# A change to a kernel

A Trainium2 kernel in raw Bass. Each change is traced through the code before it is run; then its result is given, and at the end why.

## The inputs

From the reference program:

~~~python
D_MODEL = 1024
BATCH = 1
SEQ = 512
DEPTH = 4
DEC_BATCH = 1
DEC_SEQ = 32
PAST_LEN = 256
CHUNK = 64
EPS = 1e-6
NEG_INF = -1e30
MIXER_PATTERN = ('gla', 'band_attn', 'rglru')
GLA_HEADS = 4
GLA_DK = D_MODEL // 2 // GLA_HEADS
GLA_DV = D_MODEL // GLA_HEADS
GLA_GATE_RANK = 16
GLA_GATE_TAU = 16.0
GLA_IN = 2 * GLA_HEADS * GLA_DK + 2 * GLA_HEADS * GLA_DV
ATT_HEADS = 16
ATT_DH = D_MODEL // ATT_HEADS
ATT_PREV_CHUNKS = 8
ATT_BAND = ATT_PREV_CHUNKS * CHUNK
ATT_MAX_REL = 128
LRU_WIDTH = ((4 * D_MODEL // 3 + 255) // 256) * 256
LRU_BLOCKS = 16
LRU_BLOCK = LRU_WIDTH // LRU_BLOCKS
CONV_WIDTH = 4
LRU_C = 8.0
D_FF = ((8 * D_MODEL // 3 + 255) // 256) * 256
kernel_name = 'hybrid_streaming_encoder_step'
~~~

## The kernel

This version passes the check below. Parts that the changes do not touch are left out, as marked.

~~~python
from contextlib import ExitStack
import concourse.bass as bass
from concourse import mybir
F32 = mybir.dt.float32
F32R = mybir.dt.float32r
U32 = mybir.dt.uint32
ALU = mybir.AluOpType
ACT = mybir.ActivationFunctionType
AX = mybir.AxisListType
ds = bass.ds
P = 128
D_MODEL, SEQ, DEC_SEQ, PAST = 1024, 512, 32, 256
TOK = SEQ + DEC_SEQ
HALF = TOK // 2
XT = D_MODEL // P
EPS = 1e-6
NEG_INF = -1e30
GLA_HEADS, GLA_DK, GLA_DV, GATE_RANK, GATE_TAU = 4, 128, 256, 16, 16.0
GATE_ROWS = 6 * GATE_RANK
CHUNK = 64
NCHUNK = SEQ // P
QT = SEQ // P
VT = GLA_DV // P
ATT_HEADS, ATT_DH, MAX_REL = 16, 64, 128
PAIRS = ATT_HEADS // 2
REL = 2 * MAX_REL + 1
BT_ROW = SEQ + P
CT = PAST // P
# ... lines 29 to 36 stand in the diff
LT = LRU_W // P
GT = 3
NGROUP = LT // GT
CPAD = CONV_W - 1
GATE_TILES = [[(0, 0), (1, 0)], [(0, 1), (1, 1), (2, 1)], [(1, 2), (2, 2)]]
GATE_LIST = [t for row in GATE_TILES for t in row]
GATE_SIDE = {(1, 0): (slice(0, 64), slice(0, 128)), (0, 1): (slice(96, 128), slice(0, 64)),
# ... lines 44 to 65 left out
LRU_ORDER = {lru_x(n): (1, n) for n in range(LT)} | {lru_g(n): (0, n) for n in range(LT)}
# ... lines 67 to 69 left out
KMAX = 12
KQ = XT // 2
# ... lines 72 to 75 left out
VEC_A = [("l0_norm_mix", XT), ("l0_norm_ffn", XT), ("l1_norm_mix", XT), ("l1_norm_ffn", XT),
# ... lines 77 to 79 left out
VEC_B = [("l2_lru_conv_b", LT), ("l2_lru_b_rgate", LT), ("l2_lru_b_igate", LT), ("l2_lru_lambda", LT),
         ("state_l2_h", LT), ("l2_lru_conv_w", CONV_W * LT)]
VEC_C = [("state_l2_conv", CPAD * LT)]
def columns(vectors):
    at, out = 0, {}
# ... lines 85 to 88 left out
COL_A, ROWS_A = columns(VEC_A)
# ... lines 90 to 95 left out
    at, base = 0, {}
# ... lines 97 to 107 left out
        for hf in range(2):
# ... lines 109 to 116 left out
def encoder_step(nc, d, o, layers=4):
# ... lines 118 to 130 left out
    with ctx:
        def sb(name, shape, dt=F32, c=ctx):
            return c.enter_context(nc.sbuf_tensor(name, shape, dt))
        def sem(name):
            return ctx.enter_context(nc.semaphore(name))
        x = sb("x", [P, XT, TOK])
        xg_hi = sb("xg_hi", [P, XT, TOK], F32R)
        xg_lo = sb("xg_lo", [P, XT, TOK], F32R)
        raws = sb("raw", [P, 2 * KMAX, P])
        raw = [raws[:, s * KMAX:(s + 1) * KMAX, :] for s in range(2)]
        w_his, w_los = sb("w_hi", [P, 2 * KMAX + KQ, P], F32R), sb("w_lo", [P, 2 * KMAX + KQ, P], F32R)
        w_hi, w_lo = ([t[:, s * (KMAX + KQ):s * (KMAX + KQ) + KMAX, :] for s in range(2)] for t in (w_his, w_los))
# ... lines 143 to 145 left out
        eps = sb("eps", [P, 1])
        vec_a = sb("vec_a", [P, ROWS_A])
# ... lines 148 to 151 left out
        rms5 = sb("rms5", [P, QT + 1])
        row_sq = sb("row_sq", [P, QT + 1])
        inv5 = sb("inv5", [P, QT + 1])
        rstd = sb("rstd", [P, TOK])
# ... lines 156 to 164 left out
            with ExitStack() as c:
                return make(lambda name, shape, dt=F32: sb(name, shape, dt, c))
# ... lines 167 to 174 stand in the diff
                xq = [sb(f"ffn_xq{n}", [P, 4, HALF], F32, c) for n in range(2)]
                sb("ffn_front1", [P, FH - 4, TOK], F32, c)
                tq = [sb(f"ffn_tq{n}", [P, 4, HALF], F32, c) for n in range(2)]
            b = dict(h_hi=a("h_hi", [P, FH, TOK], F32R), h_lo=a("h_lo", [P, FH, TOK], F32R), y=a("ffn_y", [P, 4, HALF]),
                     t_hi=a("ffn_t_hi", [P, 4, KQ, HALF], F32R), t_lo=a("ffn_t_lo", [P, 4, KQ, HALF], F32R),
                     raw_b=a("ffn_raw_b", [P, 2 * XT, P]), s=a("ffn_w_sums", [P, 4 * KQ, P]), xq=xq, tq=tq)
# ... lines 181 to 228 left out
        ST, FF, GL, AT, LR, EN = (with_region(m) for m in
                                  (make_start, make_ffn, make_gla, make_att, make_lru, make_end))
        slot = [ctx.enter_context(nc.psum_tensor(f"slot{s}", [P, 2, 512], F32)) for s in range(2)]
        aux = [ctx.enter_context(nc.psum_tensor(f"aux{i}", [P, 2, 512], F32)) for i in range(2)]
        A0, A1, A2, A3 = (aux[i // 2][:, i % 2, :] for i in range(4))
        def halves(ap):
            return ap.rearrange("p (a n) -> p a n", a=2)
# ... lines 236 to 244 stand in the diff
        s_mid, s_bm = sem("gla_mid"), sem("gla_b_from_mid")
        s_hi, s_lo, s_mm, s_free = sem("w_hi"), sem("w_lo"), sem("block_done"), sem("block_read")
        s_xt, s_x0, s_xhi, s_xlo = sem("x_turned"), sem("x_start"), sem("xg_hi"), sem("xg_lo")
        s_xsq, s_xad, s_sq = sem("x_square"), sem("square_added"), sem("squares_summed")
        s_st1, s_rms, s_inv, s_st2, s_rstd = (sem(n) for n in ("mean_mm", "rms", "inv_rms", "inv_spread", "inv_ready"))
        s_sg, s_h, s_hhi, s_hlo = sem("ffn_silu"), sem("ffn_h"), sem("h_hi"), sem("h_lo")
        s_rawb, s_ws, s_wh, s_wl, s_pr = (sem("seven_" + n) for n in ("raw_b_in", "w_sums", "w_hi", "w_lo", "product"))
        s_out7, s_dcp, s_tact, s_tdve, s_xd = sem("seven_summed"), sem("seven_d_b_copied"), sem("t_act"), sem("t_dve"), sem("x_from_scaled")
        s_wb, s_gm, s_z, s_abs, s_exp, s_ln, s_mn, s_g, s_b, s_e, s_df, s_ekd = (sem("gla_" + n) for n in (
            "gate_b_in", "gate_mm", "z", "abs", "exp", "ln", "min", "g", "cumsum", "exps", "diff", "exp_kd"))
        s_qe, s_ke, s_kd, s_vtm, s_vte, s_kdm, s_kde, s_atm, s_ate, s_um, s_s, s_om, s_oe, s_sil = (sem("gla_" + n) for n in (
# ... lines 256 to 262 stand in the diff
        s_kc = [sem(f"att_cache_in{c}") for c in range(2)]
        s_btm, s_tm, s_te, s_kvo, s_sm, s_sc, s_p, s_iv, s_pn, s_ptm, s_pte, s_pvm, s_ahi, s_alo = (
            sem("att_" + n) for n in ("bias_masked", "turned", "turned_read", "kv_out", "score_mm",
                                      "score", "prob", "inv_sum", "prob_normed", "prob_turned", "prob_read",
                                      "pv_mm", "y_hi", "y_lo"))
        s_qkh, s_qkl = sem("att_qk_hi"), sem("att_qk_lo")
        s_last, s_lastx = sem("att_last_pair_mm"), sem("att_last_pair_added")
# ... lines 270 to 289 left out
        def turn_bank(t, e):
            return (A3, A2)[e] if t in (2, 3) else A3[:, e * TURN_W[t]:(e + 1) * TURN_W[t]]
        def item(t):
            return (ALL, (t + 1) * P) if t < QT else (SAMPLE, PAST + DEC_SEQ)
        def heads_at(n):
            return [(h, n - GLA_STEPS * h) for h in range(GLA_HEADS) if 0 <= n - GLA_STEPS * h < 3 * GLA_STEPS]
# ... lines 296 to 301 stand in the diff
        def gate_slots(g):
            return {0: (50, 52, 57, 60, 62, 65), NGROUP - 1: (50, 53, 55, 57)}.get(g, (50, 54, 57, 59))
        def gate_bank(g, part, t):
            return aux[part % 2 if t == 1 or not g else t // 2]
        OUTER_BANK = (A1, A2, A3, A1, A0)
# ... lines 307 to 309 left out
        def w3(name):
            return d[name].rearrange("(k p) n -> p k n", p=P)
        def gain(name, m):
            return vec_a[:, ds(m + COL_A[name], 1)]
# ... lines 314 to 348 left out
        def w_raw(at):
            if s_buf[at] == "B":
                return FF["raw_b"], 0, KQ
            return (raws, 0, KMAX) if pair_at(*at) % 2 == 0 else (raws, KMAX, 0)
        def raw4(at, n):
            r, _, rest = w_raw(at)
            return tiles4(r, rest + n * KQ)
        def raw_apart(at):
            r, _, rest = w_raw(at)
# ... lines 358 to 367 stand in the diff
            return at.broadcast_to([P, XT, 3, GATE_RANK])
# ... lines 369 to 380 stand in the diff
                        sp.dma_start(ST["vec_rows"][at:at + rows, v, :], src.rearrange(form, p=P)).then_inc(s_vec, 16)
                        at += rows
# ... lines 383 to 408 left out
            for i in range(layers):
                pre, kind = f"l{i}_", MIXERS[i]
                b0 = base[i, "mix_in"]
                if kind == "gla":
# ... lines 413 to 418 left out
                    def load_state(h):
                        if h:
                            sp.wait_ge(s_om, 2 * (h + 4 * gl))
                        sp.dma_start(s_in[:, :], d[f"state_l{i}_gla"][0, h, :, :]).then_inc(s_sin, 16)
                    def store_states(h):
                        sp.wait_ge(s_s, (h + (4 * gl + 1)) * (NCHUNK + 1))
                        for n, src in zip((2, 3) if gl == 0 else (12, 13), (GL["s"][:, NCHUNK - 1, :], GL["s_out"][:, :])):
                            sp.dma_start(o[n][0, h, :, :], src).then_inc(s_sout, 16)
                    for n in range(1, GLA_BLOCKS):
                        if n < R0:
                            h, j = (n - 1) // 4, (n - 1) % 4
# ... lines 430 to 439 stand in the diff
                            store_states(h)
                            if h < GLA_HEADS - 1:
                                load_state(h + 1)
                elif kind == "att":
                    w = w3(pre + "att_w_qkv")
                    wo_att = w3(pre + "att_w_out")
# ... lines 446 to 460 left out
                    def load_part(n):
# ... lines 462 to 464 left out
                        elif n == 3 * PAIRS + EARLY:
# ... lines 466 to 470 left out
                            load(b0 + n, (b0 + n) % 2, wo_att[:, 0:kt, at:at + P], kt)
# ... lines 472 to 478 stand in the diff
                    for n in range(4, 3 * PAIRS + len(ATT_OUT)):
# ... lines 480 to 484 left out
                else:
                    w = w3(pre + "lru_w_in")
                    for n in range(LRU_BLOCKS):
                        part, tile = LRU_ORDER[n]
# ... lines 489 to 536 left out
            sp.dma_start(y_rows[:, 2:3, :], EN["rows"][:, 2:3, :]).then_inc(s_yo, 16)
            sp.wait_ge(s_ya, 1)
            sp.dma_start(y_rows[:, 3:4, :], EN["rows"][:, 3:4, :]).then_inc(s_yo, 16)
            sp.wait_ge(s_yd, 2)
            sp.dma_start(o[1][0], EN["rows"][SAMPLE, QT, :]).then_inc(s_yo, 16)
            sp.wait_ge(s_yd, 3)
            sp.dma_start(y_rows[:, 0:1, :], EN["rows"][:, 0:1, :]).then_inc(s_yo, 16)
# ... lines 544 to 550 stand in the diff
                if kt is None:
                    return
                act.wait_ge(s_raw[par], (b - par) * 8 + (16 + raw_off[par]))
                if not (isinstance(b, int) and b < 2):
                    act.wait_ge(s_mm, b - 1)
                if kt == "low":
                    act.activation(low_part(par, 0), low_raw(par), ACT.Copy).then_inc(s_hi, 1)
                else:
                    act.activation(w_hi[par][:, 0:kt, :], raw[par][:, 0:kt, :], ACT.Copy).then_inc(s_hi, 1)
            def xg_split(m, norm):
                act.activation(one(xg_hi, m), one(x, m), ACT.Copy, scale=gain(norm, m)).then_inc(s_xhi, 1)
            def x_square(k, m, par, first=False):
# ... lines 563 to 571 left out
                elif m > 2:
                    act.wait_ge(s_xad, m - 2)
                act.activation(sq_x[par][:, :], one(x, m), ACT.Square).then_inc(s_xsq, 1)
            def stat(k):
# ... lines 576 to 619 stand in the diff
                act.wait_ge(s_vc, 4)
# ... lines 621 to 623 left out
                act.activation(lam_t[0][:, :], lam_t[0][:, :], ACT.Exp, scale=-1.0).then_inc(s_le, 1)
            def gla(i, b0):
# ... lines 626 to 677 left out
                def head_rms(h):
# ... lines 679 to 681 left out
                    act.activation(GL["inv"][:, 0:SEQ], A0[:, :], ACT.Sqrt, bias=eps[:, 0:1])
                    act.activation(GL["inv"][:, SEQ:TOK], A1[:, 0:DEC_SEQ], ACT.Sqrt, bias=eps[:, 0:1]).then_inc(s_hrt, 1)
# ... lines 684 to 686 left out
                def y_split(m):
# ... lines 688 to 694 stand in the diff
                    if n == 35:
                        kd_rows(h)
                    if n in (38, 40):
                        v_rows(h, (38, 40).index(n))
                    if n in (58, 62):
                        o_read(h, (58, 62).index(n))
                    if n == 67:
                        head_rms(h)
                if b0:
# ... lines 704 to 713 stand in the diff
                        split(b0 + b + 1, (b0 + b + 1) % 2, XT)
# ... lines 715 to 722 left out
            def attention(i, b0):
                def probs(j, t):
                    z, (rows, w) = j * ITEMS + t, item(t)
                    for e in range(2):
# ... lines 727 to 730 left out
                        act.activation(AT["p"][r][rows, 0:w], AT["sc"][e][rows, 0:w], ACT.Exp, bias=AT["nmax"][rows, r:r + 1],
                                       scale=-1.0, accum_out=AT["tot"][rows, r:r + 1]).then_inc(s_p, 1)
# ... lines 733 to 827 left out
            def lru(i, b0):
# ... lines 829 to 840 left out
                def sigmoids(g, part):
                    w, tiles = gate_parts(g)[part]
# ... lines 843 to 1028 left out
            def t_x(i, q):
# ... lines 1030 to 1035 left out
                act.activation(xq[:, 2:4, :].rearrange("p a n -> p (a n)"), one(x, q + KQ), ACT.Copy,
                               scale=gain(norm, q + KQ)).then_inc(s_tact, 1)
# ... lines 1038 to 1097 left out
            for c, (cols, tiles) in enumerate(END_PARTS):
# ... lines 1099 to 1103 left out
                act.activation(EN["xf"][1][:, cols], one(x, XT - 1, cols), ACT.Copy,
                               scale=gain("final_norm", XT - 1)).then_inc(s_exf, 1)
                act.wait_ge(s_est, c + 1)
                act.activation(rms5[:, tiles[0]:tiles[-1] + 1], A2[:, 480 + tiles[0]:481 + tiles[-1]], ACT.Sqrt,
                               bias=eps[:, 0:1]).then_inc(s_erms, 1)
                act.wait_ge(s_einv, c + 1)
                act.activation(EN["rows"][:, t, 0:END_LAST], EN["rows"][:, t, 0:END_LAST], ACT.Copy, scale=inv5[:, t:t + 1])
                act.wait_ge(s_etn, c + 1)
                act.activation(EN["rows"][:, t, END_LAST:], END_AT[t], ACT.Copy,
                               scale=inv5[:, t:t + 1]).then_inc(s_ya, 1)
            act.wait_ge(s_ya, 2)
# ... lines 1115 to 1122 stand in the diff
            dve.memset(chunk_go[:, :], 1.0).then_inc(s_vk, 1)
            dve.wait_ge(s_vk, 2)
            dve.memset(chunk_go[:, 0:TOK:CHUNK], 0.0)
            dve.memset(eps[:, :], EPS).then_inc(s_vk, 1)
            def split(b, par, kt):
                if kt is None:
                    return
                dve.wait_ge(s_hi, b + 1)
                if kt == "low":
                    dve.tensor_tensor(low_part(par, 1), low_raw(par), low_part(par, 0).bitcast(F32),
                                      ALU.subtract).then_inc(s_lo, 1)
                else:
                    dve.tensor_tensor(w_lo[par][:, 0:kt, :], raw[par][:, 0:kt, :], w_hi[par][:, 0:kt, :].bitcast(F32),
                                      ALU.subtract).then_inc(s_lo, 1)
# ... lines 1137 to 1140 left out
            def xg_split(m, norm, u):
                dve.wait_ge(s_xhi, u + 1)
                dve.scalar_tensor_tensor(one(xg_lo, m), one(x, m), gain(norm, m), one(xg_hi, m).bitcast(F32),
                                         ALU.mult, ALU.subtract).then_inc(s_xlo, 1)
            def read(b, par, dst, rows=P):
                dve.wait_ge(s_mm, b + 1)
                dve.tensor_tensor(halves(dst), slot[par][0:rows, :, 0:HALF], halves(rstd[0:rows, :]),
                                  ALU.mult).then_inc(s_free, 1)
# ... lines 1149 to 1151 left out
            def stat_inv(k):
                dve.wait_ge(s_rms, k + 1)
                dve.reciprocal(inv5[:, :], rms5[:, :]).then_inc(s_inv, 1)
            def stat_take(k, dst):
                dve.wait_ge(s_st2, k + 1)
                dve.tensor_copy(dst[:, 0:SEQ], A3[:, :])
# ... lines 1158 to 1180 stand in the diff
                for v, (dst, rows) in enumerate(((vec_b, ROWS_B), (vec_c, ROWS_C)), 1):
                    dve.tensor_copy(dst[:, :], A0[:, v * P:v * P + rows]).then_inc(s_vc, 1)
            def decays_of_lru():
                e, z, z2, poly, tmp, low = lam_t
# ... lines 1185 to 1214 left out
            def gla(i, b0):
# ... lines 1216 to 1311 left out
                def y_rest(m):
                    dve.wait_ge(s_yhi, gl * XT + m + 1)
# ... lines 1314 to 1320 stand in the diff
                    if n == 28:
# ... lines 1322 to 1335 left out
                    if n in (70, 71):
# ... lines 1337 to 1345 stand in the diff
                    gate_weights()
                    stat_take(stat_of[i, "mix"], rstd)
# ... lines 1348 to 1366 stand in the diff
                    b, k = n // XT + 1, n % XT
# ... lines 1368 to 1380 left out
            def attention(i, b0):
# ... lines 1382 to 1406 left out
                def low_part(j, n):
                    name, cols = QK_COLS[n]
                    dve.wait_ge(s_qkh, 2 * j + n + 1)
                    dve.tensor_tensor(AT[name + "_lo"][:, :], AT[name][j % 2][:, cols], AT[name + "_hi"][:, :].bitcast(F32),
                                      ALU.subtract).then_inc(s_qkl, 1)
# ... lines 1412 to 1843 left out
        def _(pe):
            def turn(out, in_, at=0):
# ... lines 1846 to 1869 stand in the diff
                    turn(A0[:, v * P:v * P + rows], ST["vec_rows"][0:rows, v, :]).then_inc(s_vt, 1)
            def k_step(par, k, kt, hi, lo, k0=0, bank=None):
                for w, a, at in ((w_hi, hi, 0), (w_hi, lo, 1), (w_lo, hi, 2)):
                    for hf in range(2):
# ... lines 1874 to 1883 stand in the diff
            def mm_block(b, par, kt, hi, lo, ready=None, hooks={}, between=None, low=False, bank=None, free=None):
                pe.wait_ge(s_lo, b + 1)
                if not (isinstance(b, int) and b < 2):
                    pe.wait_ge(s_free, b - 1 if free is None else free)
                for k in range(kt):
                    if k in hooks:
                        hooks[k]()
                    if ready:
                        pe.wait_ge(ready[0], ready[1](k))
                    ins = low_step(par, k) if low else k_step(par, k, kt, hi, lo, bank=bank)
                    if k == kt - 1:
                        ins.then_inc(s_mm, 1)
                    if between:
                        between(k)
# ... lines 1898 to 1917 left out
            def stat_spread(k):
                pe.wait_ge(s_inv, k + 1)
                for t in range(QT):
                    turn(A3[:, t * P:(t + 1) * P], inv5[:, t:t + 1].broadcast_to([P, P]))
                turn(A2[:, 0:DEC_SEQ], inv5[SAMPLE, QT:QT + 1].broadcast_to([DEC_SEQ, P]), P - DEC_SEQ).then_inc(s_st2, 1)
            def first_two(i, b0, k, seen, low=False):
                p0 = b0 % 2
# ... lines 1925 to 1950 stand in the diff
                def gate(h):
                    q = h + 4 * gl
# ... lines 1953 to 1960 stand in the diff
                    wb = GL["wb"][:, h * P:(h + 1) * P]
                    pe.matmul(A2[:, 0:HALF], wb, GL["low"][:, 0:HALF], start=True, stop=True)
                    pe.matmul(A3[:, 0:HALF], wb, GL["low"][:, HALF:TOK], start=True, stop=True).then_inc(s_gm, 1)
# ... lines 1964 to 2008 left out
                def out(h, j, t):
# ... lines 2010 to 2020 left out
                    if t:
                        cols = slice(t * P, (t + 1) * P)
# ... lines 2023 to 2025 left out
                def mean_sq(h):
                    pe.wait_ge(s_hp, h + 4 * gl + 1)
# ... lines 2028 to 2034 stand in the diff
                        scores(h)
# ... lines 2036 to 2047 left out
                    if n in (55, 57, 59, 61):
                        m = 2 * (55, 57, 59, 61).index(n)
                        for at in (m, m + 1):
                            out(h, at // QT, at % QT)
# ... lines 2052 to 2058 stand in the diff
                    def step(k):
                        for h, n in heads_at((b - 1) * XT + k):
# ... lines 2061 to 2067 stand in the diff
                    z, (q, k) = j * ITEMS + t, (AT["q"][j % 2], AT["k"][j % 2])
                    if t == 0:
# ... lines 2070 to 2162 left out
                def part(n, between=None):
# ... lines 2164 to 2253 left out
            def last_project(b0, q0):
                for m in range(XT - 1):
                    mm_block(b0 + m, (b0 + m) % 2, FH, FF["h_hi"], FF["h_lo"],
                             ready=(s_hlo, lambda n: q0 + n + 1) if m == 0 else None,
                             between=lambda k: end_turn(m - 1) if m and k == 7 else None)
                b = b0 + XT - 1
                par = b % 2
# ... lines 2261 to 2334 left out
            for i in range(layers):
                if MIXERS[i] == "gla":
                    hi, lo, ready = gla(i, base[i, "mix_in"])
# ... lines 2338 to 2361 left out
        def _(pool):
            pool.memset(ident[:, :], 0.0).then_inc(s_pk, 1)
            pool.memset(ST["tri_f"][:, :], 1.0).then_inc(s_pk, 1)
            pool.memset(ST["bias_rows"][:, :], -1.0).then_inc(s_pk, 1)
# ... lines 2366 to 2368 left out
            pool.affine_select(ST["tri_f"][:, :], ST["tri_f"][:, :], pattern=[[1, P]], compare_op=ALU.is_ge, fill=0.0, base=0,
                               channel_multiplier=-1).then_inc(s_pk, 1)
# ... lines 2371 to 2390 stand in the diff
                    if m > 1:
                        pool.wait_ge(s_xad, m + ((XT - 2) * (k - 1) - 1))
                    pool.tensor_tensor(sq_sum[:, :], sq_sum[:, :], sq_x[par][:, :], ALU.add).then_inc(s_xad, 1)
                for m in range(1, XT - 1):
                    if m == XT - 2:
                        for ready, count in stored:
                            pool.wait_ge(ready, count)
# ... lines 2398 to 2406 stand in the diff
                def keys(h):
# ... lines 2408 to 2416 left out
                def squares(h):
# ... lines 2418 to 2500 left out
~~~

## The check

Each version is built for the chip and then run in the instruction-level simulator with its race detector on. The run must end, and the outputs must be finite and agree with the reference within bounds. A version can fail by a data race, a semaphore race, a deadlock, NaN or inf, wrong values, a read of memory that it has not written, or a refusal by the build. The simulator fills memory that was never written with NaN and refuses most reads of bytes that still belong to an earlier tile.

## Change 1, to the kernel above

~~~diff
--- before.py
+++ after.py
@@ -29,8 +29,10 @@
 ITEMS = QT + 1
 ALL, SAMPLE = slice(0, P), slice(P - DEC_SEQ, P)
 PAIR_STEPS = 3 * XT
-WARM_UP = 8
-SUM_AT, SPREAD_AT = 6, 2
+WARM_UP, FILL = 11, 5
+X_CHUNKS = ((0, 1), (1, 2), (2, 4), (4, 6), (6, 8))
+START_ORDER = "T0 T1 F D0 D1 T2 T3 L0 L1 D2 T4 T5 D3 L2 L3 T6 T7 D4 L4 D5 L5 D6 L6 L7 D7".split()
+SUM_AT, SPREAD_AT, ROOT_AT = 6, 2, 4
 EARLY = 5
 ATT_OUT = [XT - 1] * EARLY + [EARLY] + [XT] * (XT - EARLY)
 LRU_W, LRU_BLK, CONV_W, LRU_C = 1536, 96, 4, 8.0
@@ -167,8 +169,8 @@
         def make_start(a):
             return dict(x_rows=a("x_rows", [P, QT + 1, D_MODEL]), vec_rows=a("vec_rows", [P, 3, P]),
                         bias_rows=a("bias_rows", [ATT_HEADS, BT_ROW]), rel_rev=a("rel_rev", [ATT_HEADS, REL - 1]),
-                        tri_f=a("tri_f", [P, P]), squares=a("x_rows_sq", [P, QT + 1, D_MODEL]),
-                        gain_rows=a("gain_rows", [P, P]))
+                        tri_f=a("tri_f", [P, P]), behind=a("start_behind_gate", [P, 48 * P]), gain_rows=a("gain_rows", [P, P]),
+                        squares=a("x_rows_sq", [P, QT + 1, D_MODEL]), xs=a("x_sample_gain", [P, XT, DEC_SEQ]))
         def make_ffn(a):
             with ExitStack() as c:
                 sb("ffn_front0", [P, FH - 4, TOK], F32, c)
@@ -236,9 +238,10 @@
         def one(t, m, cols=slice(0, TOK), rows=slice(0, P)):
             return t[rows, ds(m, 1), cols].rearrange("p a n -> p (a n)")
         bias_dram = nc.dram_tensor("bias_scratch", (ATT_HEADS, BT_ROW), F32).ap()
-        s_vec, s_rel, s_bs = sem("vec_rows_in"), sem("rel_in"), sem("bias_stored")
-        s_xr, s_g0 = [sem(f"x_rows_in{t}") for t in range(QT + 1)], sem("first_gain_in")
+        s_vec, s_bias = sem("vec_rows_in"), sem("rel_in_and_bias_stored")
+        s_xr, s_xs = [sem(f"x_rows_in{c}") for c in range(len(X_CHUNKS))], sem("x_sample_and_gain_in")
         s_wlo1, s_whi1, s_x0a, s_rsq = sem("w_lo_first"), sem("w_hi_first"), sem("x_start_act"), sem("row_squares")
+        s_raw1, s_xsg, s_lown = sem("raw_first_half_in"), sem("x_sample_parts"), sem("gla_low_scaled")
         s_vk, s_pk = sem("vector_consts"), sem("pool_consts")
         s_vt, s_vc = sem("vectors_turned"), sem("vectors_ready")
         s_raw = [sem(f"raw_in{s}") for s in range(2)]
@@ -256,7 +259,7 @@
             "qe", "ke", "kd", "v_turned", "v_rows", "kd_turned", "kd_rows", "scores", "masked", "outer", "state",
             "o_mm", "o_read", "silu"))
         s_asm = sem("gla_sample_scores")
-        s_wbh, s_wbl, s_lwh, s_lwl = (sem("gla_" + n) for n in ("gate_b_hi", "gate_b_lo", "low_hi", "low_lo"))
+        s_gbh, s_gbl = (sem("gla_" + n) for n in ("gate_b_then_low_hi", "gate_b_then_low_lo"))
         s_at0, s_sin, s_sout, s_hst, s_hrt, s_hn, s_on, s_yv, s_yhi, s_ylo = (sem("gla_" + n) for n in (
             "at_zero", "state_in", "state_out", "head_mean", "head_rms", "head_inv", "o_normed", "y", "y_hi", "y_lo"))
         s_bt = [sem(f"att_bias_in{c}") for c in range(2)]
@@ -296,6 +299,8 @@
         def due(n, first, every):
             return (n - first) // every if n >= first and (n - first) % every == 0 and (n - first) // every < ITEMS else None
         GATE_RING = (A0, A1, A3)
+        def gate_late(i, h):
+            return 6 if i == 0 and h == 0 else 0
         def groups_at(n):
             at = [(g, n + LRU_PERIOD // 2 - LRU_PERIOD * g) for g in range(NGROUP)]
             return [(g, m) for g, m in at if (LRU_PERIOD // 2 if g == 0 else 0) <= m < 3 * LRU_PERIOD]
@@ -358,10 +363,15 @@
             return tiles_apart(r, rest)
         def sum_at(p0):
             return ((0, KQ, 2 * KQ, 3 * KQ), (0, KQ, 3 * KQ, 2 * KQ))[p0]
-        X_BANKS = [slot[m // 2][:, m % 2, :] for m in range(4)] + [A0, A1, A2, A3]
-        X_BY_ACT = (3, 5, 6, 7)
-        def low_part(par, n):
-            at = w_hi[par][:, 0:XT, 0:GATE_ROWS].rearrange("p k (c n) -> p k c n", n=2 * GATE_RANK)
+        X_BANKS = [A0, A1, A2, A3] * 2
+        X_BY_ACT = (2, 5, 7)
+        X_SAMPLE = slot[0][:, 1, :]
+        low_first = w_his[:, XT:2 * XT, 0:GATE_ROWS]
+        def x_copied(m):
+            by_act = len([n for n in X_BY_ACT if n <= m])
+            return m + 1 - by_act, by_act
+        def low_part(par, n, tiles=None):
+            at = (w_hi[par][:, 0:XT, 0:GATE_ROWS] if tiles is None else tiles).rearrange("p k (c n) -> p k c n", n=2 * GATE_RANK)
             return at[:, :, :, n * GATE_RANK:(n + 1) * GATE_RANK]
         def low_raw(par):
             at = raw[par][:, 0, :].rearrange("p (k n) -> p k n", k=XT).unsqueeze(2)
@@ -369,12 +379,22 @@
         block = ctx.enter_context(nc.Block())
         @block.sync
         def _(sp):
-            sp.dma_start(ST["x_rows"][SAMPLE, QT, :], d["x_sample"][0]).then_inc(s_xr[QT], 16)
-            for t in range(QT):
-                sp.dma_start(ST["x_rows"][:, t, :], d["x_prompt"][0, t * P:(t + 1) * P, :]).then_inc(s_xr[t], 16)
-            def load_vectors():
-                for v, vectors in enumerate((VEC_A, VEC_B, VEC_C)):
-                    at = 0
+            def load_x(c):
+                cols = slice(X_CHUNKS[c][0] * P, X_CHUNKS[c][1] * P)
+                sp.dma_start(ST["x_rows"][:, 0:QT, cols],
+                             d["x_prompt"][0].rearrange("(t p) n -> p t n", p=P)[:, :, cols]).then_inc(s_xr[c], 16)
+            w_first = w3("l0_gla_w_in")
+            load_x(0)
+            sp.dma_start(ST["x_rows"][SAMPLE, QT, :], d["x_sample"][0]).then_inc(s_xs, 16)
+            sp.dma_start(raw[1][:, 0:KQ, :], w_first[:, 0:KQ, 0:P]).then_inc(s_raw1, 16)
+            load_x(1)
+            load_x(2)
+            sp.dma_start(raw[1][:, KQ:XT, :], w_first[:, KQ:XT, 0:P]).then_inc(s_raw[1], 16)
+            load_x(3)
+            load_x(4)
+            def load_vectors(which):
+                for v in which:
+                    vectors, at = (VEC_A, VEC_B, VEC_C)[v], 0
                     for name, rows in vectors:
                         src = d[name]
                         form = {1: "(c p) -> c p", 2: "b (c p) -> (b c) p", 3: "a b (c p) -> (a b c) p"}[len(src.shape)]
@@ -430,10 +450,13 @@
                             c = (h * P, (h + GLA_HEADS) * P)[j] if j < 2 else D_MODEL + h * GLA_DV + (j - 2) * P
                         else:
                             c = 2 * D_MODEL + (n - R0) * P
+                        if i == 0 and n == 1:
+                            load_vectors((0,))
+                            continue
                         load(b0 + n, (b0 + n) % 2, w[:, :, c:c + P], XT)
-                        if n == 1:
+                        if n == (1 if i else 2):
                             if i == 0:
-                                load_vectors()
+                                load_vectors((1, 2))
                             load_state(0)
                         if n >= 11 and (n - 11) % 4 == 0:
                             h = (n - 11) // 4
@@ -472,7 +495,7 @@
                     for n in range(3):
                         load_part(n)
                     sp.wait_ge(s_mm, b0 + 1)
-                    sp.wait_ge(s_bs, 16)
+                    sp.wait_ge(s_bias, 32)
                     load_pair(0)
                     load_part(3)
                     load_pair(1)
@@ -544,7 +567,7 @@
             sp.wait_ge(s_yo, 16 * 5)
         @block.scalar
         def _(act):
-            act.dma_start(ST["gain_rows"][P - DEC_SEQ:P - DEC_SEQ + XT, :], d["l0_norm_mix"].rearrange("(c p) -> c p", p=P)).then_inc(s_g0, 16)
+            act.dma_start(ST["gain_rows"][P - DEC_SEQ:P - DEC_SEQ + XT, :], d["l0_norm_mix"].rearrange("(c p) -> c p", p=P)).then_inc(s_xs, 16)
             act.dma_start(raw[0][:, 0, :].rearrange("p (k n) -> p k n", k=XT), w3("l0_gla_w_gate_a")).then_inc(s_raw[0], 16)
             raw_off = [0, 0]
             def split(b, par, kt):
@@ -576,44 +599,49 @@
                 act.wait_ge(s_st1, k)
                 act.activation(rms5[:, :], A2[:, 480:481 + QT], ACT.Sqrt, bias=eps[:, 0:1]).then_inc(s_rms, 1)
             act.wait_ge(s_vk, 3)
+            act.activation(rms5[:, 0:1], eps[:, 0:1], ACT.Sqrt)
             def row_square(t):
                 rows = SAMPLE if t == QT else ALL
-                act.wait_ge(s_xr[t], 16)
+                if t == QT:
+                    act.wait_ge(s_xs, 32)
+                else:
+                    for c in range(len(X_CHUNKS)):
+                        act.wait_ge(s_xr[c], 16)
                 act.activation(ST["squares"][rows, t, :], ST["x_rows"][rows, t, :], ACT.Square,
                                accum_out=row_sq[rows, t:t + 1]).then_inc(s_rsq, 1)
-            for t in (QT, 0, 1):
-                row_square(t)
-            split(0, 0, "low")
-            act.wait_ge(s_vc, 1)
             def first_weights(part):
-                tiles = slice(part * XT // 2, (part + 1) * XT // 2)
-                act.wait_ge(s_raw[1], 16)
+                tiles = slice(part * KQ, (part + 1) * KQ)
+                act.wait_ge((s_raw1, s_raw[1])[part], 16)
                 act.activation(w_hi[1][:, tiles, :], raw[1][:, tiles, :], ACT.Copy).then_inc((s_whi1, s_hi)[part], 1)
             def x_copy(m):
-                act.wait_ge(s_xt, m + 2)
+                act.wait_ge(s_xlo, m + 1)
                 act.activation(x[:, m, 0:SEQ], X_BANKS[m], ACT.Copy).then_inc(s_x0a, 1)
             def x_part(m):
-                if m in X_BY_ACT:
-                    act.wait_ge(s_x0a, X_BY_ACT.index(m) + 1)
-                else:
-                    act.wait_ge(s_x0, len([n for n in range(m) if n not in X_BY_ACT]) + 1)
-                xg_split(m, "l0_norm_mix")
+                act.wait_ge(s_xt, m + 2)
+                act.activation(xg_hi[:, m, 0:SEQ], X_BANKS[m], ACT.Copy, scale=gain("l0_norm_mix", m)).then_inc(s_xhi, 1)
+            act.wait_ge(s_vc, 1)
             x_part(0)
             first_weights(0)
+            act.wait_ge(s_xsg, 2)
+            act.activation(xg_hi[:, :, SEQ:TOK], ST["xs"][:, :, :], ACT.Copy).then_inc(s_xsg, 1)
             x_part(1)
-            x_copy(3)
+            act.wait_ge(s_raw[0], 16)
+            act.activation(low_part(0, 0, low_first), low_raw(0), ACT.Copy).then_inc(s_hi, 1)
+            x_part(2)
+            x_part(3)
             first_weights(1)
-            x_part(2)
-            row_square(2)
-            x_part(3)
+            x_copy(2)
+            x_part(4)
+            x_part(5)
+            act.wait_ge(s_raw[0], 32)
+            act.activation(w_hi[0][:, 0:XT, :], raw[0][:, 0:XT, :], ACT.Copy).then_inc(s_hi, 1)
             x_copy(5)
-            x_part(4)
-            row_square(3)
-            x_copy(6)
-            x_part(5)
-            x_copy(7)
             x_part(6)
             x_part(7)
+            row_square(QT)
+            x_copy(7)
+            for t in range(QT):
+                row_square(t)
             act.wait_ge(s_rsq, QT + 1)
             act.activation(rms5[:, :], row_sq[:, :], ACT.Sqrt, bias=eps[:, 0:1], scale=1.0 / D_MODEL).then_inc(s_rms, 1)
             def decay_abs():
@@ -688,7 +716,7 @@
                     act.wait_ge(s_yv, gl * XT + m + 1)
                     act.activation(GL["y_hi"][:, m, :], GL["yv"][:, :], ACT.Copy).then_inc(s_yhi, 1)
                 def head_step(h, n):
-                    if n == 11:
+                    if n == 11 + gate_late(i, h):
                         gate(h)
                     if n == 26:
                         decays(h)
@@ -704,10 +732,13 @@
                     split(b0 + 1, (b0 + 1) % 2, XT)
                     stat(stat_of[i, "mix"])
                 act.wait_ge(s_wb, 96 * (gl + 1))
-                act.activation(GL["wb"][:, :], GL["wb_in"], ACT.Copy).then_inc(s_wbh, 1)
-                split(b0 + 2, b0 % 2, XT)
-                act.wait_ge(s_free, b0 + 1)
-                act.activation(GL["low"][:, :], GL["low_in"], ACT.Copy).then_inc(s_lwh, 1)
+                act.activation(GL["wb"][:, :], GL["wb_in"], ACT.Copy).then_inc(s_gbh, 1)
+                if b0:
+                    split(b0 + 2, b0 % 2, XT)
+                    act.wait_ge(s_free, b0 + 1)
+                else:
+                    act.wait_ge(s_lown, 1)
+                act.activation(GL["low"][:, :], GL["low_in"], ACT.Copy).then_inc(s_gbh, 1)
                 for n in range(XT, XT * (GLA_BLOCKS - 1)):
                     b, k = n // XT + 1, n % XT
                     if k == 1:
@@ -1115,8 +1146,7 @@
             act.dma_start(y_rows[:, 1:2, :], EN["rows"][:, 1:2, :]).then_inc(s_yo, 16)
         @block.vector
         def _(dve):
-            dve.memset(w_lo[0][:, 0, :].bitcast(F32), 0.0)
-            dve.memset(w_lo[1][:, 0:4, :].bitcast(F32), 0.0).then_inc(s_vk, 1)
+            dve.memset(w_lo[0][:, 0:3, :].bitcast(F32), 0.0).then_inc(s_vk, 1)
             dve.memset(mean_x[:, :], 1.0 / D_MODEL)
             dve.memset(row_sq[:, :], 1.0)
             dve.memset(mean_h[:, :], 1.0 / GLA_DV)
@@ -1158,23 +1188,45 @@
                 dve.tensor_copy(dst[:, SEQ:TOK], A2[:, 0:DEC_SEQ]).then_inc(s_rstd, 1)
                 dve.wait_ge(s_rstd, k + 1)
             dve.wait_ge(s_xt, 1)
-            dve.tensor_copy(x[:, :, SEQ:TOK], A3[:, 0:XT * DEC_SEQ].rearrange("p (m n) -> p m n", n=DEC_SEQ))
-            dve.tensor_copy(vec_a[:, 0:XT], A3[:, XT * DEC_SEQ:XT * DEC_SEQ + XT]).then_inc(s_vc, 1)
+            dve.tensor_copy(vec_a[:, 0:XT], X_SAMPLE[:, XT * DEC_SEQ:XT * DEC_SEQ + XT]).then_inc(s_vc, 1)
+            dve.tensor_copy(x[:, :, SEQ:TOK], X_SAMPLE[:, 0:XT * DEC_SEQ].rearrange("p (m n) -> p m n", n=DEC_SEQ)).then_inc(s_xsg, 1)
+            dve.wait_ge(s_vc, 1)
+            dve.wait_ge(s_xsg, 1)
+            dve.tensor_tensor(ST["xs"][:, :, :], x[:, :, SEQ:TOK],
+                              vec_a[:, 0:XT].unsqueeze(2).broadcast_to([P, XT, DEC_SEQ]), ALU.mult).then_inc(s_xsg, 1)
             def x_copy(m):
-                dve.wait_ge(s_xt, m + 2)
                 dve.tensor_copy(x[:, m, 0:SEQ], X_BANKS[m]).then_inc(s_x0, 1)
             def x_rest(m):
-                xg_split(m, "l0_norm_mix", m)
+                dve.wait_ge(s_xhi, m + 1)
+                dve.scalar_tensor_tensor(xg_lo[:, m, 0:SEQ], X_BANKS[m], gain("l0_norm_mix", m), xg_hi[:, m, 0:SEQ].bitcast(F32),
+                                         ALU.mult, ALU.subtract).then_inc(s_xlo, 1)
+            def first_weights(part):
+                tiles = slice(part * KQ, (part + 1) * KQ)
+                dve.wait_ge((s_whi1, s_hi)[part], part + 1)
+                dve.tensor_tensor(w_lo[1][:, tiles, :], raw[1][:, tiles, :], w_hi[1][:, tiles, :].bitcast(F32),
+                                  ALU.subtract).then_inc((s_wlo1, s_lo)[part], 1)
+            x_rest(0)
+            first_weights(0)
+            dve.wait_ge(s_xsg, 3)
+            dve.tensor_tensor(xg_lo[:, :, SEQ:TOK], ST["xs"][:, :, :], xg_hi[:, :, SEQ:TOK].bitcast(F32),
+                              ALU.subtract).then_inc(s_wlo1, 1)
+            x_rest(1)
             x_copy(0)
-            split(0, 0, "low")
+            dve.wait_ge(s_hi, 1)
+            dve.tensor_tensor(low_part(0, 1, low_first), low_raw(0), low_part(0, 0, low_first).bitcast(F32),
+                              ALU.subtract).then_inc(s_lo, 1)
             x_copy(1)
-            x_rest(0)
-            x_copy(2)
-            x_rest(1)
             x_rest(2)
+            x_rest(3)
+            x_copy(3)
+            first_weights(1)
+            x_rest(4)
+            x_rest(5)
             x_copy(4)
-            for m in range(3, XT):
-                x_rest(m)
+            split(2, 0, XT)
+            x_rest(6)
+            x_rest(7)
+            x_copy(6)
             def take_vectors():
                 dve.wait_ge(s_vt, 3)
                 dve.tensor_copy(vec_a[:, XT:ROWS_A], A0[:, XT:ROWS_A]).then_inc(s_vc, 1)
@@ -1314,7 +1366,7 @@
                     dve.tensor_tensor(GL["y_lo"][:, m, :], GL["yv"][:, :], GL["y_hi"][:, m, :].bitcast(F32),
                                       ALU.subtract).then_inc(s_ylo, 1)
                 def head_step(h, n):
-                    if n == 10:
+                    if n == 10 + gate_late(i, h):
                         gate_in(h)
                     if n == 22:
                         cumsum(h)
@@ -1337,9 +1389,9 @@
                         o_norm(h, n - 70)
                 mid, end = slice(2 * GATE_RANK, 4 * GATE_RANK), slice(4 * GATE_RANK, GATE_ROWS)
                 def gate_weights():
-                    dve.wait_ge(s_wbh, gl + 1)
+                    dve.wait_ge(s_gbh, 2 * gl + 1)
                     dve.tensor_tensor(GL["wb"][end, :], GL["wb_in"][end, :], GL["wb"][end, :].bitcast(F32),
-                                      ALU.subtract).then_inc(s_wbl, 1)
+                                      ALU.subtract).then_inc(s_gbl, 1)
                 if b0:
                     split(b0 + 1, (b0 + 1) % 2, XT)
                     stat_inv(stat_of[i, "mix"])
@@ -1348,19 +1400,18 @@
                     read(b0, b0 % 2, GL["low_in"], GATE_ROWS)
                     split(b0 + 2, b0 % 2, XT)
                 else:
+                    dve.wait_ge(s_mm, 1)
+                    dve.tensor_copy(halves(GL["low_in"]), slot[0][0:GATE_ROWS, :, 0:HALF]).then_inc(s_free, 1)
+                    take_vectors()
                     stat_inv(0)
                     gate_weights()
-                    dve.wait_ge(s_hi, 3)
-                    dve.wait_ge(s_wlo1, 2)
-                    dve.tensor_tensor(w_lo[0][:, 0:XT, :], raw[0][:, 0:XT, :], w_hi[0][:, 0:XT, :].bitcast(F32),
-                                      ALU.subtract).then_inc(s_lo, 2)
                     stat_take(0, rstd)
-                    read(0, 0, GL["low_in"], GATE_ROWS)
-                    take_vectors()
-                dve.wait_ge(s_lwh, gl + 1)
+                    dve.wait_ge(s_free, 1)
+                    dve.tensor_tensor(GL["low_in"], GL["low_in"], rstd[0:GATE_ROWS, :], ALU.mult).then_inc(s_lown, 1)
+                dve.wait_ge(s_gbh, 2 * gl + 2)
                 dve.tensor_tensor(GL["low"][mid, :], GL["low_in"][mid, :], GL["low"][mid, :].bitcast(F32),
-                                  ALU.subtract).then_inc(s_lwl, 1)
-                dve.wait_ge(s_bs, 16)
+                                  ALU.subtract).then_inc(s_gbl, 1)
+                dve.wait_ge(s_bias, 32)
                 dve.memset(GL["at"][:, :, :], 0.0)
                 dve.memset(GL["at_s"][:, :], 0.0).then_inc(s_at0, 1)
                 for n in range(XT, XT * (GLA_BLOCKS - 1)):
@@ -1846,24 +1897,29 @@
                 rows = slice(at, at + in_.shape[0])
                 return pe.transpose(out, in_, ident[rows, rows])
             pe.wait_ge(s_vk, 1)
-            zeros = w_lo[1][:, 0:4, :].rearrange("p k n -> p (k n)")
-            for n in range(WARM_UP):
-                pe.matmul(X_BANKS[n % 4][:, 0:HALF], w_lo[0][:, 0, :], zeros[:, 0:HALF], start=True, stop=True)
+            zeros = w_lo[0][:, 0:3, :].rearrange("p k n -> p (k n)")
+            def keep_warm(count):
+                for _ in range(count):
+                    pe.matmul(slot[0][:, 0, 0:HALF], w_lo[0][:, 0, :], zeros[:, 0:HALF], start=True, stop=True)
+            keep_warm(WARM_UP)
             pe.wait_ge(s_pk, 4)
-            pe.wait_ge(s_g0, 16)
-            turn(A3[:, XT * DEC_SEQ:XT * DEC_SEQ + XT], ST["gain_rows"][P - DEC_SEQ:P - DEC_SEQ + XT, :], P - DEC_SEQ)
-            pe.wait_ge(s_xr[QT], 16)
+            pe.wait_ge(s_xs, 32)
+            turn(X_SAMPLE[:, XT * DEC_SEQ:XT * DEC_SEQ + XT], ST["gain_rows"][P - DEC_SEQ:P - DEC_SEQ + XT, :], P - DEC_SEQ)
             for m in range(XT):
-                ins = turn(A3[:, m * DEC_SEQ:(m + 1) * DEC_SEQ], ST["x_rows"][SAMPLE, QT, m * P:(m + 1) * P], P - DEC_SEQ)
+                ins = turn(X_SAMPLE[:, m * DEC_SEQ:(m + 1) * DEC_SEQ], ST["x_rows"][SAMPLE, QT, m * P:(m + 1) * P], P - DEC_SEQ)
             ins.then_inc(s_xt, 1)
-            for t in range(QT):
-                pe.wait_ge(s_xr[t], 16)
-                for m in range(XT):
-                    if t == 0 and m == XT - 1:
-                        pe.wait_ge(s_vc, 1)
+            def turn_x(m):
+                chunk = [c for c, (k0, k1) in enumerate(X_CHUNKS) if k0 <= m < k1][0]
+                pe.wait_ge(s_xr[chunk], 16)
+                if m >= 4:
+                    by_dve, by_act = x_copied(m - 4)
+                    pe.wait_ge(s_xlo, m - 3)
+                    pe.wait_ge(s_x0, by_dve)
+                    if by_act:
+                        pe.wait_ge(s_x0a, by_act)
+                for t in range(QT):
                     ins = turn(X_BANKS[m][:, t * P:(t + 1) * P], ST["x_rows"][:, t, m * P:(m + 1) * P])
-                    if t == QT - 1:
-                        ins.then_inc(s_xt, 1)
+                ins.then_inc(s_xt, 1)
             def turn_vectors():
                 pe.wait_ge(s_vec, 16 * (len(VEC_A) + len(VEC_B) + len(VEC_C)))
                 for v, rows in enumerate((ROWS_A, ROWS_B, ROWS_C)):
@@ -1874,10 +1930,11 @@
                         ins = pe.matmul((slot[par] if bank is None else bank)[:, hf, 0:HALF], w[par][:, k, :], a[:, k0 + k, hf * HALF:(hf + 1) * HALF],
                                         start=(k == 0 and at == 0), stop=(k == kt - 1 and at == 2))
                 return ins
-            def low_step(par, k):
+            def low_step(par, k, tiles=None):
                 for a in (xg_hi, xg_lo):
                     for hf in range(2):
-                        ins = pe.matmul(slot[par][0:GATE_ROWS, hf, 0:HALF], w_hi[par][:, k, 0:GATE_ROWS],
+                        ins = pe.matmul(slot[par][0:GATE_ROWS, hf, 0:HALF],
+                                        w_hi[par][:, k, 0:GATE_ROWS] if tiles is None else tiles[:, k, :],
                                         a[:, k, hf * HALF:(hf + 1) * HALF], start=(k == 0 and a is xg_hi),
                                         stop=(k == XT - 1 and a is xg_lo))
                 return ins
@@ -1925,26 +1982,33 @@
                 hooks = {SUM_AT: lambda: stat_sum(k, mean_x)}
                 mm_block(b0, p0, XT, xg_hi, xg_lo, ready=(s_xlo, lambda n: seen + n + 1), hooks=hooks, low=low)
                 mm_block(b0 + 1, 1 - p0, XT, xg_hi, xg_lo, hooks={SPREAD_AT: lambda: stat_spread(k)})
-            def first_pair(b0):
-                pe.wait_ge(s_lo, 1)
-                pe.wait_ge(s_x0, 2)
-                for k in range(XT):
-                    pe.wait_ge(s_xlo, k + 1)
-                    ins = low_step(b0 % 2, k)
-                    if k == XT - 1:
-                        ins.then_inc(s_mm, 1)
-                        pe.wait_ge(s_x0a, len(X_BY_ACT))
-                        stat_spread(0)
-                    if k == 1:
-                        pe.wait_ge(s_wlo1, 1)
-                        pe.wait_ge(s_x0, 3)
-                        pe.wait_ge(s_x0a, 1)
-                        k_step((b0 + 1) % 2, 0, XT, xg_hi, xg_lo)
-                    if k == XT // 2:
-                        pe.wait_ge(s_wlo1, 2)
-                    if 0 < k < XT - 1:
-                        k_step((b0 + 1) % 2, k, XT, xg_hi, xg_lo)
-                k_step((b0 + 1) % 2, XT - 1, XT, xg_hi, xg_lo).then_inc(s_mm, 1)
+            def first_pair():
+                for name in START_ORDER:
+                    k = int(name[1:] or 0)
+                    if name[0] == "T":
+                        turn_x(k)
+                    elif name[0] == "F":
+                        keep_warm(FILL)
+                    elif name[0] == "D":
+                        pe.wait_ge(s_xlo, k + 1)
+                        if k == 0:
+                            pe.wait_ge(s_wlo1, 2)
+                        if k == KQ:
+                            pe.wait_ge(s_lo, 2)
+                        ins = k_step(1, k, XT, xg_hi, xg_lo)
+                        if k == XT - 1:
+                            ins.then_inc(s_mm, 1)
+                    else:
+                        pe.wait_ge(s_xlo, k + 1)
+                        if k == 0:
+                            pe.wait_ge(s_vc, 1)
+                            pe.wait_ge(s_xsg, 1)
+                            pe.wait_ge(s_lo, 1)
+                        ins = low_step(0, k, low_first)
+                        if k == XT - 1:
+                            ins.then_inc(s_mm, 1)
+                pe.wait_ge(s_x0, XT - len(X_BY_ACT))
+                pe.wait_ge(s_x0a, len(X_BY_ACT))
                 turn_vectors()
             def gla(i, b0):
                 gl = gla_no[i]
@@ -1953,8 +2017,7 @@
                     if h == 0:
                         if i == 0:
                             pe.wait_ge(s_vc, 4)
-                        pe.wait_ge(s_wbl, gl + 1)
-                        pe.wait_ge(s_lwl, gl + 1)
+                        pe.wait_ge(s_gbl, 2 * gl + 2)
                     else:
                         pe.wait_ge(s_ate, 2 * q)
                         pe.wait_ge(s_vte, 2 * q)
@@ -2028,7 +2091,7 @@
                     pe.matmul(A0[:, :], mean_h[:, :], GL["sq0"][:, 0:SEQ], start=True, stop=True)
                     pe.matmul(A1[:, 0:DEC_SEQ], mean_h[:, :], GL["sq0"][:, SEQ:TOK], start=True, stop=True).then_inc(s_hst, 1)
                 def head_step(h, n):
-                    if n == 9:
+                    if n == 9 + gate_late(i, h):
                         gate(h)
                     if n == 34:
                         turn_kd(h)
@@ -2052,7 +2115,7 @@
                     if n == 66:
                         mean_sq(h)
                 if i == 0:
-                    first_pair(b0)
+                    first_pair()
                 else:
                     first_two(i, b0, stat_of[i, "mix"], XT * 2 * i, low=True)
                 def steps(b):
@@ -2061,7 +2124,8 @@
                             head_step(h, n)
                     return step
                 for b in range(2, GLA_BLOCKS):
-                    mm_block(b0 + b, (b0 + b) % 2, XT, xg_hi, xg_lo, between=steps(b))
+                    mm_block(b0 + b, (b0 + b) % 2, XT, xg_hi, xg_lo, between=steps(b),
+                             hooks={ROOT_AT: lambda: stat_spread(0)} if i == 0 and b == 2 else {})
                 return GL["y_hi"], GL["y_lo"], (s_ylo, lambda n: gl * XT + n + 1)
             def attention(i, b0):
                 def scores(j, t):
@@ -2371,20 +2435,14 @@
             pool.wait_ge(s_pk, 5)
             pool.tensor_copy(tri[:, :], ST["tri_f"][:, :]).then_inc(s_pk, 1)
             flat = SEQ - 1 - MAX_REL
-            pool.dma_start(ST["rel_rev"][:, :], d["rel_rev"][:, 0:REL - 1]).then_inc(s_rel, 16)
-            pool.wait_ge(s_rel, 16)
+            pool.dma_start(ST["rel_rev"][:, :], d["rel_rev"][:, 0:REL - 1]).then_inc(s_bias, 16)
+            pool.wait_ge(s_bias, 16)
             pool.tensor_scalar(ST["bias_rows"][:, 0:flat], ST["bias_rows"][:, 0:flat], ST["rel_rev"][:, 0:1], None, ALU.mult)
             pool.tensor_scalar(ST["bias_rows"][:, flat:flat + REL - 1], ST["rel_rev"][:, :], -1.0, None,
                                ALU.mult).then_inc(s_pk, 1)
             pool.wait_ge(s_pk, 7)
-            pool.dma_start(bias_dram, ST["bias_rows"][:, :]).then_inc(s_bs, 16)
-            pool.wait_ge(s_xt, 1)
-            for part, (ready, count) in enumerate(((s_whi1, 1), (s_hi, 2))):
-                tiles = slice(part * XT // 2, (part + 1) * XT // 2)
-                pool.wait_ge(ready, count)
-                pool.tensor_tensor(w_lo[1][:, tiles, :], raw[1][:, tiles, :], w_hi[1][:, tiles, :].bitcast(F32),
-                                   ALU.subtract).then_inc(s_wlo1, 1)
-            pool.wait_ge(s_bs, 16)
+            pool.dma_start(bias_dram, ST["bias_rows"][:, :]).then_inc(s_bias, 16)
+            pool.wait_ge(s_bias, 32)
             def x_norm_sum(k, stored=()):
                 def add(m, par):
                     pool.wait_ge(s_xsq, m + (XT * (k - 1) + 1))
@@ -2398,9 +2456,7 @@
                     add(m, m % 2)
             def gla(i, b0):
                 gl = gla_no[i]
-                if i == 0:
-                    pool.wait_ge(s_rsq, QT + 1)
-                else:
+                if i:
                     pool.wait_ge(s_mm, b0)
                 for n in range(6):
                     pool.dma_start(GL["wb_in"][n * GATE_RANK:(n + 1) * GATE_RANK, :], d[f"l{i}_gla_w_gate_b"]).then_inc(s_wb, 16)
~~~

### Trace

1. The diff, in order.
   - Constants `WARM_UP, FILL`, `X_CHUNKS`, `START_ORDER`, `ROOT_AT`.
   - `make_start`: a 24 KiB `behind` pad and `xs`.
   - Semaphores merged or added: `s_bias`, `s_xs`, `s_raw1`, `s_xsg`, `s_lown`, `s_gbh`, `s_gbl`.
   - `gate_late`, `X_BANKS` (A0..A3 twice), `X_SAMPLE` in slot0 bank 1, `low_first` in `w_his`.
   - SP: x by column chunks, block 1 in two halves, vectors split.
   - ACT: new start order, squares last, gate delayed by 6 steps.
   - DVE: new start order, block 1 low parts, unscaled `low_in`, later multiply.
   - PE: `first_pair` driven by a list, `stat_spread(0)` hooked in block 2.
   - Pool: block 1 split and the `s_rsq` wait removed.

2. Region sizes. Old ST is 20480 + 1536 + 2560 + 1024 + 512 bytes up to `squares` at 26112, and ends at 47104. New: `behind` is 26112..50688, gains to 51200, `squares` to 71680, `xs` to 72704. The FFN region holds `t_hi` and `t_lo` at 17408 each, plus `raw_b` and `s` at 8192 each, plus two FH×2176 arrays. With FH 11 that is about 103 KB, so ST does not become the largest. The value of FH is not printed.

3. DMA arrivals. Does `s_xs` 32 mix partial counts? Its two DMAs add 16 each and all waits ask for 32, the full sum. `s_xr[c]` has one DMA each, awaited at 16. `s_raw1` 16 guards tiles 0:4, `s_raw[1]` 16 guards 4:8. `s_raw[0]` gets 16 for the low weights and 32 with block 2. The Trainium skill's DMA page says that only the full count means the data landed; each wait here uses one. `s_bias` reaches 16, is awaited, and only then goes to 32.

4. Weight placement. `w_hi[0]` is tiles 0:12 and `w_hi[1]` is 16:28. `low_first` is 8:16, so block 2's high part (0:8) and block 1's (16:24) both miss it. The early write of `w_hi[0][:, 0:XT]` without an `s_mm` wait therefore touches nothing that PE reads. For `w_lo[0][:, 0:3]`, the zeros are read by `keep_warm(FILL)` after T1. DVE's `split(2, 0, XT)` follows `x_rest(5)`, which needs `s_xhi` 6, which needs T5 through `s_xt` 7, issued after F. The TensorE page says matmuls complete in program order. Closed.

5. Counts of `s_hi` and `s_lo`. ACT raises `s_hi` for low (1), `first_weights(1)` (2), block 2 (3). DVE waits `s_hi` 1, then 2 (`part + 1`), then 3. `s_lo` goes 1, 2, 3. D4 waits 2, L0 waits 1, block 2 waits 3. `s_wlo1` gets 1 from the first half and 2 from the sample low part, both before D0.

6. Sample path. DVE raises `s_vc` 1 and `s_xsg` 1, waits for both, writes `xs` and raises 2. ACT waits 2, writes the high part and raises 3. DVE waits 3 before the subtract. PE's L0 opens slot0 bank 1 only after `s_vc` 1 and `s_xsg` 1, so both readers of `X_SAMPLE` are finished. F writes bank 0, another bank from the one DVE reads.

7. PSUM reuse. T4 into A0 waits `s_xlo` 1 and `x_copied(0)` = (1, 0). T5 waits (2, 0). T6 waits `s_xlo` 3 and (2, 1), the 1 being ACT's copy of tile 2. T7 waits `s_xlo` 4 and (3, 1); DVE's third copy is `x_copy(3)`. ACT and DVE reads of a bank are chained: high part, `s_xhi`, low part, then a DVE copy or an ACT copy after `s_xlo`. For tile 5 ACT waits `s_xlo` 6 while DVE moves on to A0 or A2. No shared bank is left unordered.

8. Can the start list lock? D0 needs `s_wlo1` 2: ACT gives the half weights and the sample high before `x_part(1)`. D1 needs T1. L0 needs `s_lo` 1, given before `x_rest(2)`. T6 needs ACT's `x_copy(2)`, which comes after `x_part(3)` and `first_weights(1)`, both fed by T3 and a DMA. Before `x_part(6)` ACT waits for raw block 2; its load can hang only on raw[0] being read, counted by `s_lo` 1 at most as far as printed code shows. The load's own waits are left out. The last trips, L7 and D7, raise `s_mm` to 1 and 2 in block order.

9. End of the start. PE waits `s_x0` 5 (tiles 0, 1, 3, 4, 6) and `s_x0a` 3 (2, 5, 7), then turns vectors into A0. DVE copies slot0 to `low_in` after `s_mm` 1, raising `s_free` 1, which block 2 needs. `take_vectors` waits `s_vt` 3.

10. `stat_spread(0)` at block 2, k = 4 waits `s_inv` 1. ACT has finished five row squares and the root without needing block 2. DVE takes A3 and A2, raises `s_rstd`, waits `s_free` 1, multiplies in place, raises `s_lown`. ACT copies `low`, `s_gbh` 2; DVE subtracts, `s_gbl` 2. PE's gate for head 0 is at n = 15, block 2 k = 7, after the hook, and waits `s_gbl` 2. It writes A2 and A3 only after the take. With the old n = 9 (k = 1) it would have waited for a spread not yet issued; `gate_late` moves it. Scaling after the linear projection gives the same value. For gl = 1 the waits are 3 and 4, matching four increments.

11. Later gate stages: PE 15, DVE 16, ACT 17, before `cumsum` at 22 and decays at 26. Order is kept.

12. Removed pool wait. Could `wb_in` or `low_in` now land on live ST bytes? Formerly `s_rsq` guarded the squares. Now Pool's DMA and DVE's copy can run while ACT squares rows and PE reads `vec_rows`. The pad `start_behind_gate` moves `squares` above 50688. `make_gla` is left out, so the offsets cannot be formed. The `at` memset follows `s_rms`, so all x row reads are over.

13. Values and operands. The low part takes one PSUM tensor and one SBUF tensor, which is legal. `rms5[:, 0:1]` is rewritten later by ACT itself, after its own wait for `s_rsq` 5, which also covers the earlier write. The root reads `row_sq` after `s_rsq` 5.

14. Forecast: every printed count, bank and order closes. The riskiest new access is the unguarded `wb_in` and `low_in` writing beside the row squares. The `behind` pad in `make_start` is the line meant to close it, with the offsets unseen. A pass is expected, with a data race in that region as the remaining danger.

Verdict before the run: it passes the check (chance of passing: 77 in 100).

### Result

The version passed the check. It also gave the right result on a Trainium2 chip.

## Why change 1 passed

A near version failed with a data race:

~~~text
PsumBankConflict: PSUM bank conflict (core 0): Activation READ(aux0) and the earlier DVE READ(aux0) both use PSUM bank 4, partitions 0-31, and nothing orders them: the earlier instruction is DVE instruction #11 and engine Activation is only synchronized with DVE instructions through #8.
Prior Instruction I-5437 : DVE TensorCopy wait:S[x_turned]>=2 out=[dt.float32@x_set:[[4352, 128], [1, 512]]] in=[dt.float32@aux0_set:[[1024, 128], [1, 512]]]  update:S[x_start]++1
[cut]
~~~

From that version to this one:

~~~diff
--- before.py
+++ after.py
@@ -615,5 +615,5 @@
                 act.activation(w_hi[1][:, tiles, :], raw[1][:, tiles, :], ACT.Copy).then_inc((s_whi1, s_hi)[part], 1)
             def x_copy(m):
-                act.wait_ge(s_xt, m + 2)
+                act.wait_ge(s_xlo, m + 1)
                 act.activation(x[:, m, 0:SEQ], X_BANKS[m], ACT.Copy).then_inc(s_x0a, 1)
             def x_part(m):
@@ -629,16 +629,17 @@
             act.activation(low_part(0, 0, low_first), low_raw(0), ACT.Copy).then_inc(s_hi, 1)
             x_part(2)
-            x_copy(2)
             x_part(3)
             first_weights(1)
+            x_copy(2)
             x_part(4)
             x_part(5)
-            x_copy(5)
             act.wait_ge(s_raw[0], 32)
             act.activation(w_hi[0][:, 0:XT, :], raw[0][:, 0:XT, :], ACT.Copy).then_inc(s_hi, 1)
+            x_copy(5)
             x_part(6)
             x_part(7)
+            row_square(QT)
             x_copy(7)
-            for t in range(QT + 1):
+            for t in range(QT):
                 row_square(t)
             act.wait_ge(s_rsq, QT + 1)
@@ -1195,5 +1196,4 @@
                               vec_a[:, 0:XT].unsqueeze(2).broadcast_to([P, XT, DEC_SEQ]), ALU.mult).then_inc(s_xsg, 1)
             def x_copy(m):
-                dve.wait_ge(s_xt, m + 2)
                 dve.tensor_copy(x[:, m, 0:SEQ], X_BANKS[m]).then_inc(s_x0, 1)
             def x_rest(m):
@@ -1206,5 +1206,4 @@
                 dve.tensor_tensor(w_lo[1][:, tiles, :], raw[1][:, tiles, :], w_hi[1][:, tiles, :].bitcast(F32),
                                   ALU.subtract).then_inc((s_wlo1, s_lo)[part], 1)
-            x_copy(0)
             x_rest(0)
             first_weights(0)
@@ -1213,4 +1212,5 @@
                               ALU.subtract).then_inc(s_wlo1, 1)
             x_rest(1)
+            x_copy(0)
             dve.wait_ge(s_hi, 1)
             dve.tensor_tensor(low_part(0, 1, low_first), low_raw(0), low_part(0, 0, low_first).bitcast(F32),
~~~

The near version broke at bank sharing: ACT and DVE both read each of A0 to A3. The Trainium skill's PSUM page says that two engines on one bank and quadrant at once collide, reads against reads included.

In the near version DVE ran `x_copy(0)` before `x_rest(0)`, released by `s_xt` 2. ACT's `x_part(0)` waits for the same `s_xt` 2, and nothing orders the two. The message names DVE's TensorCopy with `wait:S[x_turned]>=2`, reading aux0 in bank 4, against an Activation read. That read is likely `x_part(0)`.

Here `x_copy(0)` stands after `x_rest(1)`. DVE has then passed `dve.wait_ge(s_xhi, m + 1)`, so ACT has finished its high part of A0. DVE's own `s_xt` wait could go because `s_xhi` already implies the turned tile. The next ACT read of A0, `x_part(4)`, needs T4, and T4 waits for `s_x0` 1.

ACT's copies had the mirrored gap, since `s_xt` did not order them behind DVE's low part. `act.wait_ge(s_xlo, m + 1)` does. No message shown covers that side.

Each tile's readers now form a chain: ACT high part, DVE low part, then one copy. PE refills the bank only after `s_xlo` and the copy count.

The trace in hindsight. The forecast was right. Step 7 decided it: it chained the readers of every bank and recounted the waits of T4 to T7 as (1, 0), (2, 0), (2, 1) and (3, 1), which the code confirms. Step 2 assumed FH 11. Step 8 rested on the left-out load waits for raw block 2, and step 12 on the left-out `make_gla` offsets. The pass bears out steps 8 and 12 in the simulator: the run ended, and no access beside the row squares was reported. The chip run gave the right result too, though it does not measure the offsets.

To carry over. When a start sequence lets ACT and DVE both read one PSUM bank, check that a semaphore from one reader releases the other. A shared wait on PE's increment orders neither, and two reads collide as well.
